# A change to a kernel

A Trainium2 kernel in Tile. Each change is traced through the code before it is run; then its result is given, and at the end why.

## The inputs

From the reference program:

~~~python
D_MODEL = 1024
BATCH = 1
SEQ = 256
DEPTH = 1
RET_HEADS = 4
RET_V_DIM = D_MODEL // 2 // RET_HEADS
RET_QK_DIM = RET_V_DIM // 2
RET_CHUNK = 128
ATT_HEAD_DIM = 64
ATT_HEADS = D_MODEL // 2 // ATT_HEAD_DIM
DILATED_CONFIGS = ((128, 1), (512, 4), (2048, 16))
N_EXPERTS = 16
EC_CAPACITY_FACTOR = 2
D_FF_EXPERT = 2048
RET_QK_W = RET_HEADS * RET_QK_DIM
RET_V_W = RET_HEADS * RET_V_DIM
ATT_W = ATT_HEADS * ATT_HEAD_DIM
MIX_WIDTH = RET_V_W + ATT_W
IN_PROJ_WIDTH = 2 * RET_QK_W + 2 * RET_V_W + 3 * ATT_W
RMS_EPS = 1e-6
GN_EPS = 1e-5
MASK_VALUE = -1e30
DEPTH_2 = 2
POOL_GROUPS = 4
POOL_GROUP_DIM = 128
POOL_WIDTH = POOL_GROUPS * POOL_GROUP_DIM
POOL_WINDOWS = (2, 4, 8, 16)
LRU_HEADS = 10
LRU_HEAD_DIM = 128
LRU_WIDTH = LRU_HEADS * LRU_HEAD_DIM
CONV_WIDTH = 4
LRU_C = 8.0
D_FF = 2816
EPS = 1e-6
IN_WIDTH = POOL_WIDTH + 2 * LRU_WIDTH + 2 * D_MODEL
_drawn_inputs = setup_inputs
def setup_inputs(seed=0):
    out = dict(first_inputs(seed))
    for name, value in second_inputs(seed + 1).items():
        if name != "x":
            out[name + "_2"] = value
    return out
def setup_inputs(seed=0):
    import zlib
    import numpy as np
    out = dict(_drawn_inputs(seed))
    spreads = {}
    factors = {'g_pre_mix': 3.035,
     'g_post_ffn': 8.0,
     'norm_ffn1_2': 5.054,
     'norm_mix_2': 3.944,
     'pool_b_2': 51.052,
     'conv_b_2': 3.479,
     'lru_b_a_2': 49.927,
     'lru_b_x_2': 38.147,
     'norm_ffn2_2': 5.966,
     'final_norm_2': 8.734}
    for name, (base, spread) in spreads.items():
        noise = np.random.default_rng([zlib.crc32(name.encode()), seed]).standard_normal(out[name].shape)
        drawn = base * np.exp(spread * noise) if base else spread * noise
        out[name] = __import__('jax').numpy.asarray(drawn.astype(out[name].dtype))
    for name, factor in factors.items():
        out[name] = (out[name] * factor).astype(out[name].dtype)
    return out
~~~

## The kernel

This version passes the check below. Parts that the changes do not touch are left out, as marked.

~~~python
import math
from contextlib import ExitStack
import concourse.bass as bass
import concourse.tile as tile
from concourse import mybir
from concourse.masks import make_identity
F32 = mybir.dt.float32
F32R = mybir.dt.float32r
I32 = mybir.dt.int32
AF = mybir.ActivationFunctionType
OP = mybir.AluOpType
AX = mybir.AxisListType
PSUM = bass.MemoryType.PSUM
P = 128
D = 1024
KT = 8
S = 256
RA, RB = 4, 4
RATE = 0.5
PM = 4
# ... lines 21 to 23 left out
def half(n):
    return slice(n * 512, (n + 1) * 512)
def tok(t):
    return slice(t * P, (t + 1) * P)
class K:
    def __init__(s, ctx, tc):
        s.ctx, s.tc, s.nc = ctx, tc, tc.nc
        s.cp = ctx.enter_context(tc.tile_pool(name="const", bufs=1))
# ... lines 32 to 38 stand in the diff
        s.mhalf = s.cp.tile([P, 1], F32, name="mhalf")
        s.nc.vector.memset(s.mhalf, -0.5)
    def unit(s, view, t=None):
        if t is None:
            t = s.ring.tile([P, 2048], F32, tag="w", name="w")
        if len(view.shape) == 4:
            t = t.rearrange("p (a b c) -> p a b c", a=view.shape[1], b=view.shape[2])
        elif len(view.shape) == 3:
            a, b = view.shape[1:]
            t = t[:, : a * b].rearrange("p (a b) -> p a b", a=a)
        else:
            t = t[:, : view.shape[1]]
        for i in range(view.shape[1]) if len(view.shape) == 4 else (slice(None),):
            s.udma = s.nc.sync.dma_start(t[:, i], view[:, i])
        if s.front:
            s.queue(s.udma, s.front)
            s.front = None
        return t
    def block(s, view):
        s.nblock += 1
        sh = view.shape
        if s.nblock % 3 == 0 and s.nblock < 18 or s.nblock > 18:
            h = sh[1] // 2
            return [s.unit(view[:, i * h:(i + 1) * h]) for i in range(2)]
        t = s.ringb.tile([P, 4096], F32, tag="w", name="w")
        if len(sh) == 3:
            t = t.rearrange("p (a b) -> p a b", a=sh[1])
        s.udma = s.nc.sync.dma_start(t, view)
# ... lines 67 to 77 stand in the diff
        t = s.wp.tile([P, 2, n], F32R, tag="w", name="hl")
        if len(shape) == 3:
            t = t.rearrange("p i (a b) -> p i a b", a=shape[1])
        a = s.nc.scalar.activation(t[:, 0], src, AF.Copy)
        b = (eng or s.nc.vector).tensor_tensor(t[:, 1], src, t[:, 0].bitcast(F32), OP.subtract)
        if s.after:
            for i, j in zip((a, b), s.after):
                s.queue(i, j)
        s.parts = (a, b)
        return t[:, 0], t[:, 1]
    def queue(s, ins, behind):
        s.tc.add_manual_dep(ins.ins, behind.ins.name, mybir.DependencyInfo(mybir.DependencyClass.NoSync, mybir.DependencyReason.DATA))
    def mm3(s, out, st, mv, start, stop):
# ... lines 91 to 94 left out
        if s.behind:
            s.queue(a, s.behind)
    def bank(s, tag, shape=(512,)):
        return s.ps.tile([P, *shape], F32, tag=tag, name=tag, bufs=4 if tag == "acc" else 2)
    def accs(s):
        return [[s.bank("acc") for n in range(2)] for t in range(2)]
    def tokmm(s, acc, st, w, first, last, ts=(0, 1), ns=(0, 1)):
        for n in ns:
            for t in ts:
                s.mm3(acc[t][n], (st[0][:, tok(t)], st[1][:, tok(t)]), (w[0][:, half(n)], w[1][:, half(n)]), first, last)
    def finish(s, acc, t, pairs, a, b):
# ... lines 106 to 136 left out
        V = s.nc.vector
# ... lines 138 to 148 left out
    def load_rows(s, group, eng):
        rows = s.pd.tile([P, P], F32, tag="rows", name="rows", bufs=2)
        r = 0
        for _, v in group:
            yield rows, eng.dma_start(rows[r:r + v.shape[0], :], v)
            r += v.shape[0]
    def cols(s, group, rows, name):
        nc = s.nc
        res = {}
        n = sum(v.shape[0] for _, v in group)
        pt = s.bank("tr")
        nc.tensor.transpose(pt[:, :n], rows[:n, :], s.ident[:n, :n])
# ... lines 161 to 163 left out
        for k, v in group:
            res[k] = c[:, r:r + v.shape[0]]
            r += v.shape[0]
        res["all"] = c
        return res
    def consts(s):
        nc = s.nc
        V = nc.vector
        N = 2 * S
        di = s.tmp(I32)
        nc.gpsimd.iota(di.rearrange("p (t j) -> p t j", t=2), pattern=[[-P, 2], [1, S]], base=0, channel_multiplier=-1)
        d = s.tmp()
        V.tensor_copy(d, di)
        r12 = s.pe.tile([P, 2048], F32, tag="yg", name="r12")[:, :2 * N].rearrange("p (a n) -> p a n", a=2)
        dl = s.pa.tile([P, 2, N], F32, tag="dl", name="dl")
        s.r1, s.r2, s.dist, s.lnn = r12[:, 0, :], r12[:, 1, :], dl[:, 0, :], dl[:, 1, :]
# ... lines 180 to 185 stand in the diff
            mi = s.tmp(I32)
            V.tensor_scalar(mi, di, b, None, OP.bitwise_and)
            mf = s.tmp()
            V.tensor_copy(mf, mi)
            V.scalar_tensor_tensor(n, mf, 0.0, n, OP.is_equal, OP.add)
        V.tensor_scalar(s.lnn, n, 0.0, -1e30, OP.is_equal, OP.mult)
        for c in (2.0, 3.0):
            q = s.tmp()
            V.tensor_scalar(q, n, c, math.log(c), OP.is_equal, OP.mult)
            V.tensor_tensor(s.lnn, s.lnn, q, OP.add)
    def tmp(s, dt=F32):
        return s.pd.tile([P, 512], dt, tag="tmp", name="tmp", bufs=6)
    def ada(s, I, i, u):
        return s.block(I["w_ada"][0, u * 512:(u + 1) * 512, i * D:(i + 1) * D].rearrange("(a p) n -> p a n", p=P))
    def mod_bank(s, I, i):
        pt = s.bank("up")
        for u in range(2):
            w = s.ada(I, i, u)
            for a in range(4):
                for n in range(2):
                    r = 32 * (2 * (a % 2) + n)
                    k = 4 * u + a
                    s.nc.tensor.matmul(pt[r:r + 32, :], s.cb[:, k, :], w[a // 2][:, a % 2, half(n)], start=k < 2, stop=k > 5)
        m = s.tmp()
        s.nc.vector.tensor_copy(m, pt)
        return m
    def mod_cols(s, I, i):
        V = s.nc.vector
        m = s.mod_bank(I, i)
        tp = s.bank("tr", (4, P))
        for j in range(4):
            s.nc.tensor.transpose(tp[:, j, :], m[:, tok(j)], s.ident)
        mc = s.sm.tile([P, 2, 4], F32, tag="mc", name="mc", bufs=4)
        v = tp.rearrange("p j (a n r) -> p a n j r", a=2, n=2)[:, :, :, :, 0]
        V.tensor_tensor(mc, s.bada[:, 8 * i:8 * i + 8].rearrange("p (n j) -> p n j", n=2), v[:, 0], OP.add)
        V.tensor_tensor(mc, mc, v[:, 1], OP.add)
        return mc.rearrange("p n j -> p (n j)")
    def pieces(s, src):
        sh = list(src.shape)
        if len(sh) == 3:
            m = 512 // sh[2]
            vs = [src[:, i:i + m, :] for i in range(0, sh[1], m)]
        else:
            vs = [src[:, i:i + 512] for i in range(0, sh[1], 512)]
        res = []
        for v in vs:
            t = s.wp.tile([P, 2, 512], F32R, tag="w", name="hl")
            if len(sh) == 3:
                t = t.rearrange("p i (a b) -> p i a b", a=v.shape[1])
            s.nc.scalar.activation(t[:, 0], v, AF.Copy)
            s.npiece += 1
            eng = s.nc.gpsimd if s.npiece % PM == 0 else s.nc.vector
# ... lines 238 to 266 stand in the diff
        xn = s.pa.tile([P, D], F32, tag="xn", name="xn", bufs=2)
        ss = s.sm.tile([P, 3], F32, tag="ss", name="ss")[:, :2]
        for n in range(2):
            nc.scalar.activation(xn[:, half(n)], x[:, t, half(n)], AF.Square, accum_out=ss[:, n:n + 1])
        y, q = s.rstd(ss, D, 1e-6)
        for n in range(2):
            nc.vector.tensor_scalar(xn[:, half(n)], x[:, t, half(n)], y, q, OP.mult, OP.mult)
        return xn
    def residual(s, t, x, src, g, y):
        nc = s.nc
        p = s.pa.tile([P, D], F32, tag="xn", name="p", bufs=2)
        for n in range(2):
            nc.vector.tensor_tensor(p[:, half(n)], src[n], g[:, half(n)], OP.mult)
        for n in range(2):
            nc.vector.scalar_tensor_tensor(x[:, t, half(n)], p[:, half(n)], y, x[:, t, half(n)], OP.mult, OP.add)
    def rms(s, src, out=None, behind=None):
        ss = s.sm.tile([P, 3], F32, tag="ss", name="ss")[:, :len(src)]
        junk = s.tmp()
        for n, i in enumerate(src):
            s.nc.scalar.activation(junk[:, :i.shape[1]], i, AF.Square, accum_out=ss[:, n:n + 1])
        y, q = s.rstd(ss, D, 1e-6, behind)
        out = y if out is None else out
        s.nc.vector.tensor_tensor(out, y, q, OP.mult)
        return out
    def first(s, I, mid):
        nc, tc = s.nc, s.tc
        V, A, G, T = nc.vector, nc.scalar, nc.gpsimd, nc.tensor
        pa, pd, pe, sm = s.pa, s.pd, s.pe, s.sm
        x = s.cp.tile([P, 2, D], F32, name="x")
        rows = s.rows
        for t in range(2):
            nc.sync.dma_start(x[:, t, :], I["x"][0, tok(t), :])
        group = [(n, rows(I[n])) for n in ("c", "g_pre_mix", "g_pre_ffn", "b_ada")]
        c0 = s.cols(group, [r for r, _ in s.load_rows(group, A)][0], "cols0")
        s.bada = c0["b_ada"]
        lg = sm.tile([P, 8], F32, name="lg", bufs=1)
        for i, n in enumerate(("ret_decay_fwd", "ret_decay_bwd")):
            A.dma_start(lg[:, 4 * i:4 * i + 4], s.bcast(I[n], 4))
        wr = sm.tile([P, KT, 16], F32, name="wr", bufs=1)
        A.dma_start(wr.rearrange("p (q r) e -> p q (r e)", r=4), I["w_router"][0].rearrange("(q p r) e -> p q (r e)", p=P, r=4))
        sc = s.sc = sm.tile([P, KT], F32, name="sc", bufs=1)
        A.activation(sc, c0["c"], AF.Silu)
        s.cb = sm.tile([P, KT, 32], F32, name="cb", bufs=1, tag="cb")
# ... lines 310 to 315 stand in the diff
        for hf in range(4):
            for r in range(4):
                T.matmul(pt[32 * hf:32 * hf + 32, r, :], fourth[:, r, :], v[:, hf, :], start=True, stop=True)
        fcol = sm.tile([P, 4, 14], F32, name="fcol", bufs=1)
        V.tensor_copy(fcol, pt)
        s.fcol = fcol.rearrange("p r k -> p k r")
        xn = [s.norm_rows(t, x) for t in range(2)]
        xT = []
        for k in range(0, KT, 2):
            pt = s.bank("acc", (2, S))
            for j in range(2):
                for t in range(2):
                    T.transpose(pt[:, j, tok(t)], xn[t][:, tok(k + j)], s.ident)
            xT.append(pt)
        sc_m = s.mod_cols(I, 1)
        am = sm.tile([P, KT], F32, name="am", bufs=1)
        V.scalar_tensor_tensor(am, sc_m, 1.0, c0["g_pre_mix"], OP.add, OP.mult)
        NH = S + 2
        hx = [pd.tile([P, KT * NH], F32R, tag=n, name=n) for n in ("hh", "hl")]
        h = [i.rearrange("p (k n) -> p k n", k=KT) for i in hx]
        for k in range(KT):
            src = xT[k // 2][:, k % 2, :]
            A.activation(h[0][:, k, :S], src, AF.Identity, scale=am[:, k:k + 1])
            V.scalar_tensor_tensor(h[1][:, k, :S], src, am[:, k:k + 1], h[0][:, k, :S].bitcast(F32), OP.mult, OP.subtract)
        t4 = lambda tag, sh: pa.tile([P, *sh], F32, tag=tag, name=tag)
        aq, ak, av = t4("aq", (4, S)), t4("ak", (4, S)), t4("av", (2, 512))
        rqk, rv, rg = t4("rqk", (4, S)), t4("rv", (2, 512)), t4("rg", (4, S))
        wv = I["w_in"][0].rearrange("(k p) f -> p k f", p=P)
        wide = lambda c: s.block(wv[:, :, c * 512:(c + 1) * 512])
        us = {}
        def chan(c, j, n):
# ... lines 347 to 350 left out
            for q in range(2):
                w, = s.pieces(us[c // 2][q][:, :, o:o + P])
                for k in range(4):
                    kk = 4 * q + k
                    s.mm3(pt, (w[0][:, k, :], w[1][:, k, :]), (h[0][:, kk, :n], h[1][:, kk, :n]), kk == 0, kk == KT - 1)
            return pt
        us = {c: wide(c) for c in (5, 3, 4)}
        pts = [s.bank("up") for t in range(2)]
        for q in range(2):
            for i, w in enumerate(s.pieces(us[5][q])):
                k = 4 * q + i
                for t in range(2):
                    s.mm3(pts[t], (h[0][:, k, tok(t)], h[1][:, k, tok(t)]), (w[0][:, 0, :], w[1][:, 0, :]), k == 0, k == KT - 1)
        for t in range(2):
            A.activation(av[:, t, :], pts[t], AF.Copy)
        for c, dst in ((6, aq), (8, ak)):
            for j in range(2):
                A.activation(dst[:, j, :], chan(c, j, S), AF.Copy)
        s.consts()
        a, e, z, z2, p, q = [sm.tile([P, 8], F32, name=f"lt{i}", bufs=1) for i in range(6)]
        V.tensor_scalar(a, lg, -1.0, None, OP.mult)
        V.tensor_tensor(a, a, lg, OP.min)
        A.activation(e, a, AF.Exp)
        s.log1p(p, e, z, z2, q)
        V.scalar_tensor_tensor(lg, lg, 0.0, p, OP.min, OP.subtract)
        dk = pe.tile([P, 2048], F32, tag="dk", name="dk").rearrange("p (h n) -> p h n", h=4)
        for hd in range(4):
            V.tensor_scalar(dk[:, hd, :], s.r1, lg[:, hd:hd + 1], None, OP.mult)
            V.scalar_tensor_tensor(dk[:, hd, :], s.r2, lg[:, 4 + hd:5 + hd], dk[:, hd, :], OP.mult, OP.add)
            A.activation(dk[:, hd, :], dk[:, hd, :], AF.Exp)
        sh_m = s.mod_cols(I, 0)
        shb = sm.tile([P, KT, 32], F32, name="shb", bufs=1, tag="cb")
        V.tensor_copy(shb, sh_m[:, :, None].to_broadcast([P, KT, 32]))
        A.activation(h[0][:, :, S:], sh_m[:, :, None].to_broadcast([P, KT, 2]), AF.Copy)
        V.tensor_tensor(h[1][:, :, S:], sh_m[:, :, None].to_broadcast([P, KT, 2]), h[0][:, :, S:].bitcast(F32), OP.subtract)
        def shift(c):
            pt = s.bank("tr", (S,))
            for k in range(KT):
                for n in range(2):
                    r = 32 * (2 * (k % 2) + n)
                    o = (c[n] % 2) * S
                    T.matmul(pt[r:r + 32, :], shb[:, k, :], us[c[n] // 2][k // 4][:, k % 4, o:o + S], start=k < 2, stop=k > 5)
            m = s.tmp()[:, :S]
            V.tensor_copy(m, pt)
            tp = s.bank("tr", (2, P))
            for j in range(2):
                T.transpose(tp[:, j, :], m[:, tok(j)], s.ident)
            b = sm.tile([P, 2, 2], F32, tag="shc", name="shc", bufs=2)
            v = tp.rearrange("p j (a n r) -> p a n j r", a=2, n=2)[:, :, :, :, 0]
# ... lines 400 to 403 left out
        for n, dst in enumerate((aq, ak)):
            for j in range(2):
                V.tensor_scalar(dst[:, j, :], dst[:, j, :], bq[:, n, j:j + 1], None, OP.add)
        bv = shift((10, 11)).rearrange("p n j -> p (n j)")
        ya = pa.tile([P, 4, S], F32, tag="ya", name="ya")
        att = {}
        def att_a(p):
            pts = [s.bank("acc") for i in range(2)]
            for t in range(2):
                for i in range(2):
                    r = slice(64 * i, 64 * i + 64)
# ... lines 415 to 432 left out
        def att_b(p):
            for i in range(2):
                w = att[p][i]
                tp = s.bank("tr", (2, S))
# ... lines 437 to 461 left out
        def ret_v(hd, v):
            tp = s.bank("tr", (2, P))
# ... lines 464 to 466 left out
        def ret_b(hd):
            py = s.bank("acc", (2, P))
            pr = prs[hd].rearrange("p (s t) -> p s t", s=2)
            for t in range(2):
                for st in range(2):
                    T.matmul(py[:, t, :], pr[:, st, tok(t)], rv[:, st, tok(hd)], start=st == 0, stop=st == 1)
# ... lines 473 to 476 left out
            A.activation(ysb[:, :, tok(hd)], py, AF.Copy)
        v8, y8, q8 = [sm.tile([P, 8], F32, name=n, bufs=1) for n in ("v8", "y8", "q8")]
        def ret_n(hd):
            c = slice(2 * hd, 2 * hd + 4)
            V.tensor_scalar(v8[:, c], mv[:, c, 1], 1e-5, None, OP.add)
            G.tensor_tensor(y8[:, c], v8[:, c], s.mhalf.to_broadcast([P, 4]), OP.pow)
# ... lines 483 to 486 left out
            for d in (hd, hd + 1):
                for t in range(2):
                    o = ysb[:, t, tok(d)]
                    i = 2 * d + t
                    V.tensor_scalar(o, o, mv[:, i, 0:1], y8[:, i:i + 1], OP.subtract, OP.mult)
        def ret_y(hd):
            pt = s.bank("tr")[:, :S]
            for t in range(2):
                T.transpose(pt[:, tok(t)], ysb[:, t, tok(hd)], s.ident)
            f = rg[:, hd, :]
            V.tensor_tensor(f, pt, f, OP.mult)
            A.activation(y[0][:, hd, :], f, AF.Copy)
            V.tensor_tensor(y[1][:, hd, :], f, y[0][:, hd, :].bitcast(F32), OP.subtract)
# ... lines 500 to 513 stand in the diff
                5: [(att_a, 3), (att_c, 1)], 6: [(att_b, 2)], 7: [(att_c, 2)], 8: [(att_b, 3), (ret_a, 0)], 9: [(att_c, 3), (ret_a, 1)],
                10: [(ret_v, 0), (ret_v, 1)], 11: [(ret_b, 0)], 12: [(ret_v, 2), (ret_v, 3), (ret_b, 1)],
                13: [(ret_b, 2), (ret_n, 0)], 14: [(ret_b, 3)], 15: [(ret_n, 2)]}
        att_a(0)
        for n, c in enumerate((7, 9, 0, 1, 2, 3, 4, 5)):
            for j in range(2):
                i = 2 * n + j
                pt = chan(c, j, NH)
                sca = 0.125 if c == 1 else 1.0
                b = sm.tile([P, 1], F32, tag="bcol", name="bcol", bufs=4)
                A.activation(b, pt[:, S:S + 1], AF.Copy, scale=sca)
                if c in (2, 3):
                    rvt[2 * (c - 2) + j] = dst = s.tmp()[:, :S]
                else:
                    dst = {7: aq[:, 2 + j, :], 9: ak[:, 2 + j, :], 0: rqk[:, j, :], 1: rqk[:, 2 + j, :],
                           4: rg[:, j, :], 5: rg[:, 2 + j, :]}[c]
                A.activation(dst, pt[:, :S], AF.Silu if c in (4, 5) else AF.Identity, bias=b, scale=sca)
# ... lines 531 to 533 left out
                if i == 5:
                    gm = yg[:, D:]
                    nc.sync.dma_start(gm, s.bcast(I["g_post_mix"], D))
                    s.mod_sum_rows(accm[2], gm)
                if i == 9:
                    bf = s.mod_sum_cols(3, accm[3])
                if i == 13:
                    sc_f = s.mod_sum_cols(4, accm[4])
                    af = sm.tile([P, KT], F32, name="af", bufs=1)
                    V.scalar_tensor_tensor(af.rearrange("p (q r) -> p q r", r=4), sc_f, 1.0, s.fcol[:, :2, :], OP.add, OP.mult)
                    bf = bf.rearrange("p q r -> p (q r)")
# ... lines 545 to 550 left out
        for c in (1, 0):
            wu[2 * c], wu[2 * c + 1] = s.block(I["w_out"][0, c * 512:(c + 1) * 512, :].rearrange("(j p) n -> p j n", p=P))
        y = [pd.tile([P, KT * NH], F32R, tag=n, name="y" + n)[:, :KT * S].rearrange("p (k n) -> p k n", k=KT) for n in ("hh", "hl")]
        acc = s.accs()
        def mmo(k, ws, first, last, ts=(0, 1)):
            for n in range(2):
                for t in ts:
                    s.mm3(acc[t][n], (y[0][:, k, tok(t)], y[1][:, k, tok(t)]), ws[n], first, last)
        for c in (2, 3):
            for j in range(2):
                k = 2 * c + j
                A.activation(y[0][:, k, :], ya[:, k - 4, :], AF.Copy)
                G.tensor_tensor(y[1][:, k, :], ya[:, k - 4, :], y[0][:, k, :].bitcast(F32), OP.subtract)
# ... lines 564 to 566 left out
        pt = s.bank("up", (16,))
        wrs = sm.tile([P, 16], F32, name="wrs", bufs=1)
        V.tensor_reduce(wrs, wr.rearrange("p k e -> p e k"), AX.X, OP.add)
        T.matmul(pt, one, wrs, start=True, stop=True)
# ... lines 571 to 573 left out
        G.iota(io, pattern=[[1, 32]], base=1, channel_multiplier=0)
        iof = sm.tile([P, 1, 32], F32, name="iof", bufs=1)
        V.tensor_copy(iof[:, 0, :], io)
        ne = 16
        ones = s.tmp()[:ne, :S]
        V.memset(ones, 1.0)
        ret_y(3)
# ... lines 581 to 600 stand in the diff
        def logits(t):
            xT = [s.tmp().rearrange("p (j t) -> p j t", j=4) for hf in range(2)]
            for hf in range(2):
                pt = s.bank("acc", (4, P))
                for j in range(4):
                    T.transpose(pt[:, j, :], s.quads(x[:, t, :], 4 * hf + j), s.ident)
                if hf:
                    V.tensor_copy(xT[hf], pt)
                else:
                    A.activation(xT[hf], pt, AF.Copy)
            pl = s.bank("up", (ne,))
            for k in range(KT):
                T.matmul(pl, xT[k // 4][:, k % 4, :], awr[:, k, :], start=k == 0, stop=k == KT - 1)
            y2[t] = s.rms([x[:, t, half(n)] for n in range(2)])
            V.scalar_tensor_tensor(lt[:, t, :], pl, y2[t], bwr, OP.mult, OP.add)
            V.tensor_reduce(mx[:, t:t + 1], lt[:, t, :], AX.X, OP.max, negate=True)
# ... lines 617 to 703 stand in the diff
            y = s.rms([i for i, _ in src], yx[:, t:t + 1], s.pin)
            for n, (i, o) in enumerate(src):
                a = V.tensor_tensor(i, i, s.gf[:, o], OP.mult)
                if s.pin and n:
                    s.queue(a, s.pin)
            def add():
                for i in range(2):
                    o = x[:, t, half(i)]
                    s.pin = V.scalar_tensor_tensor(o, bank[i], y, o, OP.mult, OP.add)
                    if t:
                        s.queue(s.pin, s.xs)
            return add
        return x, end
# ... lines 717 to 731 stand in the diff
            for q in range(2):
# ... lines 733 to 738 stand in the diff
                        k = 4 * q + r
                        xk = xe[k // 2][:, k % 2, ec] if e else x0[:, k, :]
                        for g in range(4):
                            col = u[2 * r + g // 2].rearrange("p (c a j) -> p a c j", a=2, j=4)[:, g % 2]
                            T.matmul(gu[i][32 * g:32 * g + 32, :], xk, col, start=k == 0, stop=k == KT - 1)
            h = s.tmp()
            A.activation(h, gu[0], AF.Silu)
            if e == 1:
                steps = later()
                ye, s.gf = next(steps)
            elif e == 2:
                next(steps)
            elif e:
                mid()
            if e:
                for t in range(2):
                    fin(t)
            V.tensor_tensor(h, h, gu[1], OP.mult)
            pt = s.bank("tr", (4, P))
            hj = h.rearrange("p (c j) -> p j c", j=4)
            for j in range(4):
# ... lines 760 to 765 stand in the diff
                    for n in range(2):
                        T.matmul(py[t][n], s.ident, ye[t][:, half(n)], start=True, stop=False)
# ... lines 768 to 791 stand in the diff
                res = [([], py[t]) for t in range(2)]
                for t in range(2):
                    for n in range(2):
                        r = slice(64 * n, 64 * n + 64)
                        T.matmul(py[t][n], gT[r, tok(t)], pr[r, :], start=False, stop=True)
                        res[t][0].append((py[t][n], half(n)))
            def fin(t, e=e, gT=gT, pr=pr):
                for n in range(2):
                    pt = s.bank("tr")
                    r = slice(64 * n, 64 * n + 64)
                    T.matmul(pt, gT[r, tok(t)], pr[r, :], start=True, stop=True)
                    if e == 0:
                        V.tensor_copy(ye[t][:, half(n)], pt)
                    else:
                        V.tensor_tensor(ye[t][:, half(n)], ye[t][:, half(n)], pt, OP.add)
        return res
    def open2(s):
        ctx, tc = s.ctx, s.tc
        s.wp = ctx.enter_context(tc.tile_pool(name="wp", bufs=9, reuse_waits="tile"))
        s.sm = ctx.enter_context(tc.tile_pool(name="small", bufs=3, reuse_waits="tile"))
        s.hp = ctx.enter_context(tc.tile_pool(name="hp", bufs=1, reuse_waits="tile"))
        s.mp = ctx.enter_context(tc.tile_pool(name="mp", bufs=1, reuse_waits="tile"))
    def work(s, tag, shape=(S,), dt=F32):
        bufs = {"a": 10, "e": 10, "v": 4, "th": 2, "uc": 5, "gw": 4, "t": 1, "ug": 1, "gs": 2, "vs": 2}[tag]
        return s.mp.tile([P, *shape], dt, tag=tag, name=tag, bufs=bufs)
    def hilo(s, src):
        hi, lo = s.work("a", dt=F32R), s.work("e", dt=F32R)
        s.hi = s.nc.scalar.activation(hi, src, AF.Copy)
        s.nc.vector.tensor_tensor(lo, src, hi.bitcast(F32), OP.subtract)
# ... lines 821 to 823 left out
    def norm(s, t, x, upd, g, xn=None, both=False):
        nc = s.nc
        if xn is None:
            xn = s.hp.tile([P, D], F32, tag="xn", name="xn", bufs=1)
# ... lines 828 to 845 left out
    def cols_h(s, t, n, xn, h, behind=None):
        nc = s.nc
        pt = s.bank("tr", (4, P))
# ... lines 849 to 855 left out
    def boundary(s, x, end, upd, stage):
# ... lines 857 to 862 left out
        xn = s.norm(0, x, upd, g)
# ... lines 864 to 881 left out
        pt = s.bank("up", (2, S))
        stage.head(0, pt, 0, 14)
        xn = s.norm(1, x, upd, g)
# ... lines 885 to 887 left out
        stage.after = s.cols_h(1, 1, xn, h, s.mm)
# ... lines 889 to 891 left out
        pt = s.bank("up", (2, S))
# ... lines 893 to 913 left out
        V = nc.vector
# ... lines 915 to 925 left out
class FFN:
# ... lines 927 to 937 left out
        self.us, self.w0 = self.units(0), [[], []]
# ... lines 939 to 958 left out
        pt = s.bank("tr", (2, P))
# ... lines 960 to 965 left out
    def up(self, c):
        s, nc = self.s, self.s.nc
        us = self.units(c)
# ... lines 969 to 986 left out
        self.acc = s.accs()
# ... lines 988 to 1003 left out
class Mixer:
# ... lines 1005 to 1012 left out
        s, V = self.s, self.s.nc.vector
        self.h = h
        self.w0 = [self.gw(c) for c in range(2)]
# ... lines 1016 to 1032 left out
    def proj(self, u, j, eng=None):
        pt = self.s.bank("up")[:, :S]
        self.s.chanmm(pt, self.s.split(u[:, :, tok(j)], eng), self.h)
        return pt
    def pool_tile(self, u, j, gi):
        s = self.s
        V, A, G = s.nc.vector, s.nc.scalar, s.nc.gpsimd
        W = 2 << gi
        pt = self.proj(u, j)
        up = s.work("uc", (16 + S,))
# ... lines 1043 to 1045 left out
        for b in range(gi + 1):
            nx = s.work("uc", (16 + S,))
            sh = 1 << b
# ... lines 1049 to 1058 left out
        V, po = s.nc.vector, self.po[gi]
# ... lines 1060 to 1065 left out
        pt = self.proj(u, j)
# ... lines 1067 to 1069 left out
    def conv(self, hd):
        s = self.s
        V, A = s.nc.vector, s.nc.scalar
# ... lines 1073 to 1080 left out
        for src, o, eng in ((g, gs, s.nc.gpsimd), (v, vs, V)):
# ... lines 1082 to 1084 left out
    def gates(self, hd):
        s = self.s
        V, A = s.nc.vector, s.nc.scalar
# ... lines 1088 to 1098 left out
        self.exp = A.activation(aa, th[:, 0, :], AF.Exp, scale=col(self.l4), bias=col(self.l4))
# ... lines 1100 to 1117 left out
        pt = s.bank("up", (2, S))
# ... lines 1119 to 1125 left out
    def run(self):
        s, nc, H = self.s, self.s.nc, self.H
        V, A, G = nc.vector, nc.scalar, nc.gpsimd
# ... lines 1129 to 1148 left out
        s.after = None
        for c in range(5):
# ... lines 1151 to 1171 left out
            if c == 0:
                acc = s.accs()
# ... lines 1174 to 1204 left out
        acc = s.accs()
# ... lines 1206 to 1227 left out
        def turn(c):
            tp = s.bank("tr", (2, S))
# ... lines 1230 to 1253 left out
def launch(tc, I, out):
    nc = tc.nc
    with ExitStack() as ctx:
# ... lines 1257 to 1264 left out
        with ExitStack() as c1:
            s.c1, s.c0 = c1, ExitStack()
            s.pd = c1.enter_context(tc.tile_pool(name="pd", bufs=1))
            s.sm = c1.enter_context(tc.tile_pool(name="small1", bufs=4))
            s.pa = c1.enter_context(tc.tile_pool(name="pa", bufs=1))
            s.ringb = s.c0.enter_context(tc.tile_pool(name="ringb", bufs=RB))
            s.pe = s.c0.enter_context(tc.tile_pool(name="pe", bufs=1))
            s.wp = s.c0.enter_context(tc.tile_pool(name="wpa", bufs=4))
# ... lines 1273 to 1289 left out
            mid = lambda: next(step, None)
# ... lines 1291 to 1335 left out
~~~

## The check

Each version is built for the chip and then run in the instruction-level simulator with its race detector on. The run must end, and the outputs must be finite and agree with the reference within bounds. A version can fail by a data race, a semaphore race, a deadlock, NaN or inf, wrong values, a read of memory that it has not written, or a refusal by the build. The simulator fills memory that was never written with NaN and refuses most reads of bytes that still belong to an earlier tile. Tile gives a tile its slot at its first write; tiles of one tag take their slots in the order in which the code first writes them, while other ready work may be reordered; a deadlock over slots is found when the kernel is built.

## Change 1, to the kernel above

~~~diff
--- before.py
+++ after.py
@@ -32,7 +32,7 @@
         s.ring = ctx.enter_context(tc.tile_pool(name="ring", bufs=RA))
         s.ringb = None
         s.after = s.behind = s.front = s.pin = None
-        s.nblock = s.npiece = 0
+        s.nblock = s.npiece = s.nx = 0
         s.ps = ctx.enter_context(tc.tile_pool(name="ps", bufs=2, space=PSUM))
         s.ident = s.cp.tile([P, P], F32, name="ident")
         make_identity(tc.nc, s.ident)
@@ -67,11 +67,12 @@
         h = sh[1] // 2
         return [t[:, :h], t[:, h:]]
     def xblock(s, v, cut=1):
-        t = s.ringx.tile([P, 8192], F32, tag="w", name="w")
-        m = 8192 // cut
+        s.nx += 1
+        t = (s.ringx if s.nx % 3 else s.ringy).tile([P, 8192], F32, tag="w", name="w")[:, :v.shape[1]]
+        m = v.shape[1] // cut
         for i in range(cut):
             s.udma = s.nc.sync.dma_start(t[:, i * m:(i + 1) * m], v[:, i * m:(i + 1) * m])
-        return [t[:, i:i + 1024] for i in range(0, 8192, 1024)]
+        return [t[:, i:i + 1024] for i in range(0, v.shape[1], 1024)]
     def split(s, src, eng=None):
         shape = list(src.shape)
         n = math.prod(shape[1:])
@@ -180,6 +181,8 @@
         V.tensor_scalar(s.r1, d, 0.0, None, OP.max)
         V.tensor_scalar(s.r2, d, -1.0, 0.0, OP.mult, OP.max)
         V.tensor_tensor(s.dist, s.r1, s.r2, OP.add)
+        s.early = s.sm.tile([P, P], F32, name="early", bufs=1)
+        V.tensor_scalar(s.early, s.r2[:, :P], 0.0, None, OP.is_gt)
         n = s.tmp()
         V.tensor_scalar(n, s.dist, 64.0, None, OP.is_le)
         for b in (3, 15):
@@ -238,29 +241,35 @@
             eng.tensor_tensor(t[:, 1], v, t[:, 0].bitcast(F32), OP.subtract)
             res.append((t[:, 0], t[:, 1]))
         return res
-    def mod_row(s, I, i, acc, eng):
-        s.nc.gpsimd.memset(acc, 0.0)
-        eng.dma_start(acc[0:1, :], I["b_ada"][0:1, i * D:(i + 1) * D])
-    def mod_unit(s, w, u, acc, first):
-        for a in range(2):
-            c = s.sc[:, 2 * u + a:2 * u + a + 1]
-            if first and u + a == 0:
-                s.nc.vector.tensor_scalar(acc, w[:, a, :], c, None, OP.mult)
-            else:
-                s.nc.vector.scalar_tensor_tensor(acc, w[:, a, :], c, acc, OP.mult, OP.add)
-    def mod_sum_cols(s, i, acc):
-        pt = s.bank("acc", (KT, 2))
-        for k in range(KT):
-            s.nc.tensor.matmul(pt[:, k, :], s.quads(acc, k), s.one[:, :2], start=True, stop=True)
+    def mod_half(s, w, u, m, bias=None):
+        V = s.nc.vector
+        pt = s.bank("up")
+        for a in range(4):
+            for n in range(2):
+                r = 32 * (2 * (a % 2) + n)
+                s.nc.tensor.matmul(pt[r:r + 32, :], s.cb[:, 4 * u + a, :], w[a // 2][:, a % 2, half(n)], start=a < 2, stop=a > 1)
+        if u:
+            V.tensor_tensor(m, pt, m, OP.add)
+        elif bias is not None:
+            V.tensor_tensor(m, pt, bias, OP.add)
+        else:
+            V.tensor_copy(m, pt)
+    def mod_sum_cols(s, i, m):
+        V = s.nc.vector
+        tp = s.bank("tr", (4, P))
+        for r in range(4):
+            s.nc.tensor.transpose(tp[:, r, :], m.rearrange("p (c r) -> p r c", r=4)[:, r, :], s.ident)
         mc = s.sm.tile([P, 2, 4], F32, tag="mc", name="mc", bufs=4)
-        s.nc.vector.tensor_tensor(mc, s.fcol[:, 2 + 2 * i:4 + 2 * i, :], pt.rearrange("p (q r) o -> p q r o", r=4)[:, :, :, 0], OP.add)
+        v = tp.rearrange("p j (a n r) -> p a n j r", a=2, n=2)[:, :, :, :, 0]
+        V.tensor_tensor(mc, s.fcol[:, 2 + 2 * i:4 + 2 * i, :], v[:, 0], OP.add)
+        V.tensor_tensor(mc, mc, v[:, 1], OP.add)
         return mc
     def quads(s, ap, k):
         return ap.rearrange("p (q c r) -> p q r c", r=4, c=P)[:, k // 4, k % 4, :]
-    def mod_sum_rows(s, acc, out):
+    def mod_sum_rows(s, m, out):
         for n in range(2):
             pt = s.bank("acc")
-            s.nc.tensor.matmul(pt, s.one, acc[:, half(n)], start=True, stop=True)
+            s.nc.tensor.matmul(pt, s.sel[:, n, :], m, start=True, stop=True)
             s.nc.vector.tensor_tensor(out[:, half(n)], pt, out[:, half(n)], OP.mult)
     def norm_rows(s, t, x):
         nc = s.nc
@@ -310,6 +319,14 @@
         V.tensor_copy(s.cb, sc[:, :, None].to_broadcast([P, KT, 32]))
         one = s.one = sm.tile([P, P], F32, name="one", bufs=1)
         V.memset(one, 1.0)
+        s.sel = sm.tile([P, 2, P], F32, name="sel", bufs=1)
+        nc.gpsimd.memset(s.sel, 0.0)
+        for r in range(4):
+            nc.gpsimd.memset(s.sel[32 * r:32 * r + 1, r % 2, :], 1.0)
+        bias2 = sm.tile([P, 512], F32, name="bias2", bufs=1)
+        nc.gpsimd.memset(bias2, 0.0)
+        for n in range(2):
+            A.dma_start(bias2[32 * n:32 * n + 1, :], I["b_ada"][0:1, 2 * D + 512 * n:2 * D + 512 * n + 512])
         pt = s.bank("tr", (4, 14))
         v = c0["all"][:, 16:72].rearrange("p (k h) -> p h k", h=4)
         fourth = s.ident.rearrange("p (c r) -> p r c", r=4)
@@ -500,14 +517,13 @@
         gm = af = bf = awr = bwr = None
         accm = {}
         def mod_step(i):
-            j, u = 2 + i // 4, i % 4
-            if u == 0:
-                accm[j] = t4("av", (D,)) if j == 5 else pa.tile([P, D], F32, tag="xn", name="macc", bufs=2)
-                if j == 2:
-                    s.mod_row(I, j, accm[j], A)
-            if u % 2 == 0:
-                accm["w"] = s.ada(I, j, u // 2)
-            s.mod_unit(accm["w"][u % 2], u, accm[j], j > 2)
+            j, u = 2 + i // 4, i % 4 // 2
+            if i % 4 == 0:
+                accm[j] = t4("av", (512,)) if j == 5 else pa.tile([P, 512], F32, tag="xn", name="m", bufs=2)
+            if i % 2 == 0:
+                accm["w"] = s.ada(I, j, u)
+            else:
+                s.mod_half(accm["w"], u, accm[j], bias2 if j == 2 else None)
         rvt = {}
         bias = lambda pt, sc: (lambda b: A.activation(b, pt[:, S:S + 1], AF.Copy, scale=sc))
         side = {0: [], 1: [(att_a, 1)], 2: [(att_b, 0)], 3: [(att_a, 2), (att_c, 0)], 4: [(att_b, 1)],
@@ -581,20 +597,28 @@
         for k in range(2):
             mmo(k, s.pieces(wu[0][:, k, :]), False, False)
         ws = [s.pieces(wu[1][:, k, :]) for k in range(2)]
-        ex0 = []
-        def extra(*tiles):
+        w0 = {}
+        s.last0 = None
+        def next_dma():
+            if s.last0:
+                s.queue(s.udma, s.last0)
+            s.last0 = s.udma
+        def extra(v, o, *tiles):
+            us = []
             for pool, tag, m, n in tiles:
-                u = pool.tile([P, m], F32, tag=tag, name="wx", bufs=n)
-                o = sum(i.shape[1] for i in ex0)
-                s.udma = nc.sync.dma_start(u, s.rows_x(I, "w_down_e", 0, 0)[:, o:o + m])
-                ex0.append(u)
+                u = pool.tile([P, m if m != 2048 else KT * NH], F32, tag=tag, name="wx", bufs=n)[:, :m]
+                s.udma = nc.sync.dma_start(u, v[:, o:o + m])
+                next_dma()
+                o += m
+                us.append(u)
+            return us
         t1 = lambda tag: (pa, tag, 1024, 1)
-        extra(*[t1(i) for i in ("aq", "ak", "rqk", "rv")])
+        rows0 = lambda n, b: s.rows_x(I, n, 0, b)
+        up1 = extra(rows0("w_up_e", 1), 4096, *[t1(i) for i in ("aq", "ak", "rqk")])
         lt = sm.tile([P, 2, ne], F32, name="lt", bufs=1)
         aff = sm.tile([P, 2, ne], F32, name="aff", bufs=1)
         mx = sm.tile([P, 2], F32, tag="mx", name="mx")
         ssum = sm.tile([P, 2], F32, tag="sme", name="sme")
-        pa_t = s.bank("tr")
         y2 = [None, None]
         def to_x(t):
             s.residual(t, x, acc[t], gm, s.rms(acc[t]))
@@ -617,87 +641,119 @@
             s.exp = A.activation(aff[:, t, :], lt[:, t, :], AF.Exp, bias=mx[:, t:t + 1], accum_out=ssum[:, t:t + 1])
             V.reciprocal(ssum[:, t:t + 1], ssum[:, t:t + 1])
             V.tensor_scalar(aff[:, t, :], aff[:, t, :], ssum[:, t:t + 1], None, OP.mult)
-            T.transpose(pa_t[:ne, tok(t)], aff[:, t, :], s.ident)
         for t in range(2):
             for k in range(2):
                 mmo(2 + k, ws[k], False, k == 1, (t,))
             to_x(t)
         s.c0.close()
-        s.ringx = s.c1.enter_context(s.tc.tile_pool(name="ringx", bufs=3, reuse_waits="tile"))
-        w0 = [s.xblock(s.rows_x(I, n, 0, 0)) for n in ("w_gate_e", "w_up_e")]
+        s.ringx = s.c1.enter_context(s.tc.tile_pool(name="ringx", bufs=2, reuse_waits="tile"))
+        s.ringy = s.c1.enter_context(s.tc.tile_pool(name="ringy", bufs=1, reuse_waits="tile"))
+        for n in ("w_gate_e", "w_up_e"):
+            w0[n, 0] = s.xblock(rows0(n, 0))
+            next_dma()
+        up1 += extra(rows0("w_up_e", 1), 7168, t1("rv"))
+        v = rows0("w_gate_e", 1)
+        us = []
+        for j in range(0, 8192, 2048):
+            us.append(s.unit(v[:, j:j + 2048]))
+            next_dma()
+        w0["w_gate_e", 1] = us
+        dn1 = extra(rows0("w_down_e", 1), 0, t1("ya"))
+        w0["w_up_e", 1] = extra(rows0("w_up_e", 1), 0, (pd, "hh", 2048, 1), (pd, "hl", 2048, 1)) + up1
+        w0["w_down_e", 0] = s.xblock(rows0("w_down_e", 0))
+        next_dma()
+        xn2, tmp2 = (pa, "xn", 1024, 2), (pd, "tmp", 512, 6)
+        dn1 += extra(rows0("w_down_e", 1), 1024, xn2, xn2, tmp2, tmp2)
         for t in range(2):
             logits(t)
-        flat = lambda i: pd.tile([P, KT * NH], F32R, tag=i, name="x" + i)[:, :2 * D].rearrange("p (t d) -> p t d", t=2)
-        xh, xl = flat("hh"), flat("hl")
-        xs = [pa.tile([P, D], F32, tag="xn", name="xs", bufs=2) for t in range(2)]
-        for n in range(2):
-            for t in range(2):
-                o = half(n)
-                s.queue(A.activation(xs[t][:, o], x[:, t, o], AF.Identity, scale=y2[t]), s.exp)
-                A.activation(xh[:, t, o], xs[t][:, o], AF.Copy)
-                G.tensor_tensor(xl[:, t, o], xs[t][:, o], xh[:, t, o].bitcast(F32), OP.subtract)
-        at = pa_t[:ne, :S]
-        wk = s.tmp()[:ne, :S]
-        m8 = sm.tile([P, 8], F32, tag="m8", name="m8", bufs=1)[:ne]
-        for i in range(4):
-            V.max(m8, wk if i else at)
-            V.match_replace(wk, m8, wk if i else at, -1.0)
-        V.tensor_scalar(wk, wk, -1.0, None, OP.is_equal)
-        ce = s.tmp()[:ne, :S]
-        V.tensor_tensor_scan(ce, ones, wk, 0.0, OP.mult, OP.add)
-        V.tensor_tensor(ce, ce, wk, OP.mult)
-        pt = s.bank("tr")
+        bc = s.bank("tr")[:, :S]
         for t in range(2):
-            T.transpose(pt[:, t * ne:(t + 1) * ne], ce[:, t * P:(t + 1) * P], s.ident[:ne, :ne])
-        pos = pt[:, :2 * ne].rearrange("p (t e o) -> p t e o", t=2, o=1)
+            T.matmul(bc[:, tok(t)], aff[:, t, 0:1].to_broadcast([P, P]), s.ident, start=True, stop=True)
+        cnt = sm.tile([P, 2, 3], F32, name="cnt", bufs=1)
+        rank = sm.tile([P, 2], F32, name="rank", bufs=1)
+        junk = s.tmp()
+        sl0 = sm.tile([P, 2, 32], F32, name="sl0", bufs=1)
+        gts0 = sm.tile([P, 2, 32], F32, name="gts0", bufs=1)
+        x0 = sm.tile([P, KT, 32], F32, name="x0", bufs=1, tag="cb")
+        for t in range(2):
+            a0 = aff[:, t, 0:1]
+            jk = lambda i: junk[:, i * P:(i + 1) * P]
+            V.scalar_tensor_tensor(jk(0), bc[:, tok(t)], a0, s.early, OP.is_equal, OP.mult, accum_out=cnt[:, t, 0:1])
+            for i in range(2):
+                V.scalar_tensor_tensor(jk(1 + i), bc[:, tok(i)], a0, one, OP.is_ge if t > i else OP.is_gt, OP.mult, accum_out=cnt[:, t, 1 + i:2 + i])
+        V.tensor_tensor(rank, cnt[:, :, 0], cnt[:, :, 1], OP.add)
+        V.scalar_tensor_tensor(rank, rank, 1.0, cnt[:, :, 2], OP.add, OP.add)
+        for t in range(2):
+            V.tensor_scalar(sl0[:, t], iof[:, 0], rank[:, t:t + 1], y2[t], OP.is_equal, OP.mult)
+        for t in range(2):
+            V.tensor_scalar(gts0[:, t], iof[:, 0], rank[:, t:t + 1], aff[:, t, 0:1], OP.is_equal, OP.mult)
         gts = pa.tile([P, 2, ne, 32], F32, tag="rg", name="gts")
         sall = pa.tile([P, 2, ne, 32], F32R, tag="dl", name="sall")
-        x0 = sm.tile([P, KT, 32], F32, name="x0", bufs=1, tag="cb")
-        for e in (slice(0, 1), slice(1, ne)):
+        xe, xs, ces = [], [], []
+        def gather0(k):
+            pt = s.bank("tr")[:, :32]
             for t in range(2):
-                sh = [P, e.stop - e.start, 32]
-                V.tensor_tensor(sall[:, t, e], pos[:, t, e].to_broadcast(sh), iof.to_broadcast(sh), OP.is_equal)
-        for t in range(2):
-            G.tensor_tensor(gts[:, t], sall[:, t].bitcast(F32), aff[:, t, :, None].to_broadcast([P, ne, 32]), OP.mult)
-        xe = []
-        def gather(k, n, pt, dst):
+                T.matmul(pt, s.quads(x[:, t, :], k), sl0[:, t], start=t == 0, stop=t == 1)
+            A.activation(x0[:, k, :], pt, AF.Identity, scale=af[:, k:k + 1], bias=bf[:, k:k + 1])
+        def choose():
+            at = s.bank("acc")[:ne, :S]
             for t in range(2):
-                sl = sall[:, t, :n].rearrange("p e c -> p (e c)")
-                T.matmul(pt, s.quads(xh[:, t, :], k), sl, start=t == 0, stop=False)
-                T.matmul(pt, s.quads(xl[:, t, :], k), sl, start=False, stop=t == 1)
-            s.xev = V.tensor_scalar(dst, pt, af[:, k:k + 1], bf[:, k:k + 1], OP.mult, OP.add)
-        def gather0(k):
-            gather(k, 1, s.bank("tr")[:, :32], x0[:, k, :])
+                T.transpose(at[:, tok(t)], aff[:, t, :], s.ident)
+            wk = s.tmp()[:ne, :S]
+            m8 = sm.tile([P, 8], F32, tag="m8", name="m8", bufs=1)[:ne]
+            for i in range(4):
+                V.max(m8, wk if i else at)
+                V.match_replace(wk, m8, wk if i else at, -1.0)
+            V.tensor_scalar(wk, wk, -1.0, None, OP.is_equal)
+            ce = s.tmp()[:ne, :S]
+            V.tensor_tensor_scan(ce, ones, wk, 0.0, OP.mult, OP.add)
+            V.tensor_tensor(ce, ce, wk, OP.mult)
+            ces.append(ce)
+        def spread():
+            pt = s.bank("tr")
+            for t in range(2):
+                T.transpose(pt[:, t * ne:(t + 1) * ne], ces[0][:, t * P:(t + 1) * P], s.ident[:ne, :ne])
+            pos = pt[:, :2 * ne].rearrange("p (t e o) -> p t e o", t=2, o=1)
+            flat = lambda i: pd.tile([P, KT * NH], F32R, tag=i, name="x" + i)[:, :2 * D].rearrange("p (t d) -> p t d", t=2)
+            xs.extend(flat(i) for i in ("hh", "hl"))
+            sh = [P, ne, 32]
+            for t in range(2):
+                V.tensor_tensor(sall[:, t], pos[:, t].to_broadcast(sh), iof.to_broadcast(sh), OP.is_equal)
+                G.tensor_tensor(gts[:, t], sall[:, t].bitcast(F32), aff[:, t, :, None].to_broadcast(sh), OP.mult)
+            for n in range(2):
+                for t in range(2):
+                    o = half(n)
+                    A.activation(xs[0][:, t, o], x[:, t, o], AF.Identity, scale=y2[t])
+                    V.scalar_tensor_tensor(xs[1][:, t, o], x[:, t, o], y2[t], xs[0][:, t, o].bitcast(F32), OP.mult, OP.subtract)
         def gathers(k):
             if not xe:
                 xe.extend(t4(n, (2, 512)) for n in ("aq", "ak", "rqk", "rv"))
-            gather(k, ne, s.bank("acc"), xe[k // 2][:, k % 2, :])
+            pt = s.bank("acc")
+            for t in range(2):
+                sl = sall[:, t].rearrange("p e c -> p (e c)")
+                for i in range(2):
+                    T.matmul(pt, s.quads(xs[i][:, t, :], k), sl, start=t + i == 0, stop=t + i == 2)
+            V.tensor_scalar(xe[k // 2][:, k % 2, :], pt, af[:, k:k + 1], bf[:, k:k + 1], OP.mult, OP.add)
         def later():
             row = pa.tile([P, D], F32, tag="xn", name="row", bufs=2)
             s.queue(nc.sync.dma_start(row[0:1, :], I["b_ada"][0:1, 5 * D:]), s.udma)
             s.queue(nc.sync.dma_start(row[32:33, :], I["g_post_ffn"]), s.udma)
             gf = t4("ya", (D,))
-            yield [flat(n)[:, t, :].bitcast(F32) for t, n in enumerate(("hh", "hl"))], gf
+            yield [pd.tile([P, KT * NH], F32, tag=n, name="y" + n)[:, :D] for n in ("hh", "hl")], gf
             for n in range(2):
                 pt = s.bank("tr")
                 T.matmul(pt, one[32:33, :], row[32:33, half(n)], start=True, stop=True)
                 V.tensor_copy(gf[:, half(n)], pt)
                 pt = s.bank("tr")
-                T.matmul(pt, one, accm[5][:, half(n)], start=True, stop=False)
+                T.matmul(pt, s.sel[:, n, :], accm[5], start=True, stop=False)
                 T.matmul(pt, one[0:1, :], row[0:1, half(n)], start=False, stop=True)
                 V.tensor_tensor(gf[:, half(n)], pt, gf[:, half(n)], OP.mult)
             yield
         def first_expert(w, b):
-            if w == "w_down_e" and b == 0:
-                extra(t1("ya"), *[(pa, "xn", 1024, 2)] * 2, *[(pd, "tmp", 512, 6)] * 2)
-                return [u[:, i:i + 512] for u in ex0 for i in range(0, u.shape[1], 512)]
-            if b == 0:
-                return w0[w == "w_up_e"]
-            v = s.rows_x(I, w, 0, b)
-            if w == "w_gate_e":
-                return [u[:, i:i + 1024] for u in [s.unit(v[:, j:j + 2048]) for j in range(0, 8192, 2048)] for i in (0, 1024)]
-            return s.xblock(v)
-        ye = s.experts(I, x0, xe, gts, gather0, gathers, later, mid, first_expert)
+            if (w, b) in w0:
+                return w0[w, b]
+            return dn1 + s.xblock(rows0(w, b)[:, 4096:])
+        ye = s.experts(I, x0, xe, gts, gts0, gather0, gathers, choose, spread, later, mid, first_expert)
         yx = s.cp.tile([P, 2], F32, name="yx")
         def end(t):
             src, bank = ye[t]
@@ -717,15 +773,15 @@
     def rows_x(s, I, w, e, b):
         n = 1024 if w == "w_down_e" else 512
         return I[w][0, e, n * b:n * b + n, :].rearrange("(p r) f -> p (r f)", p=P)
-    def experts(s, I, x0, xe, gts, gather0, gathers, later, mid, first_expert):
+    def experts(s, I, x0, xe, gts, gts0, gather0, gathers, choose, spread, later, mid, first_expert):
         nc = s.nc
         V, A, T = nc.vector, nc.scalar, nc.tensor
         pa = s.pa
         NE = gts.shape[2]
         def load(w, e, b):
-            if e == 0:
-                return first_expert(w, b)
-            return s.xblock(s.rows_x(I, w, e, b), 4 if e == NE - 1 and w == "w_down_e" and b else 1)
+            us = first_expert(w, b) if e == 0 else s.xblock(s.rows_x(I, w, e, b), 4 if e == NE - 1 and w == "w_down_e" and b else 1)
+            m = 512 if w == "w_down_e" else 1024
+            return [u[:, i:i + m] for u in us for i in range(0, u.shape[1], m)]
         for e in range(NE):
             ec = slice(e * 32, e * 32 + 32)
             gu = [s.bank("acc") for _ in range(2)]
@@ -733,6 +789,8 @@
                 if e == 0:
                     for k in range(4 * q, 4 * q + 4):
                         gather0(k)
+                    if q:
+                        choose()
                 for i, w in enumerate(("w_gate_e", "w_up_e")):
                     u = load(w, e, q)
                     for r in range(4):
@@ -760,6 +818,8 @@
                 T.transpose(pt[:, j, :], hj[:, j, :], s.ident)
             ht = s.tmp().rearrange("p (j c) -> p j c", j=4)
             A.activation(ht, pt, AF.Copy)
+            if e == 0:
+                spread()
             if e == NE - 1:
                 py = s.accs()
                 for t in range(2):
@@ -768,24 +828,21 @@
             pt = s.bank("tr")
             for t in range(2):
                 gr = s.sm.tile([P, 4, 32], F32, tag="gr", name="gr", bufs=2)
-                a = V.tensor_copy(gr, gts[:, t, e:e + 1, :].to_broadcast([P, 4, 32]))
-                if e == 0:
-                    s.queue(a, s.xev)
+                V.tensor_copy(gr, (gts[:, t, e:e + 1, :] if e else gts0[:, t:t + 1, :]).to_broadcast([P, 4, 32]))
                 T.transpose(pt[:, tok(t)], gr.rearrange("p a b -> p (a b)"), s.ident)
             gT = s.sm.tile([P, S], F32, tag="gT", name="gT", bufs=2)
             A.activation(gT, pt[:, :S], AF.Copy)
             dn = s.bank("up")
             for b in range(2):
                 u = load("w_down_e", e, b)
-                w = [i[:, n:n + 512] for i in u for n in (0, 512)] if u[0].shape[1] == 1024 else u
                 for j in range(8):
                     g = 2 * b + j // 4
                     for n in range(2):
                         r = 64 * n + 32 * (j % 2)
-                        T.matmul(dn[r:r + 32, :], ht[:, j % 4, 32 * g:32 * g + 32], w[2 * j + n], start=b == 0 and j < 2, stop=b == 1 and j > 5)
-                if e + b == 0:
-                    for k in range(KT):
-                        gathers(k)
+                        T.matmul(dn[r:r + 32, :], ht[:, j % 4, 32 * g:32 * g + 32], u[2 * j + n], start=b == 0 and j < 2, stop=b == 1 and j > 5)
+            if e == 0:
+                for k in range(KT):
+                    gathers(k)
             pr = pa.tile([P, 512], F32, tag="xn", name="pr", bufs=2)
             V.tensor_copy(pr, dn)
             if e == NE - 1:
~~~

### Trace

1. The hunks, in order.
 - `s.nx` counter. `xblock` takes every third block from a new pool `ringy`, sizes the view by `v.shape[1]`.
 - `s.early` [128,128] in `sm`, from `s.r2`.
 - `mod_row`/`mod_unit` give way to `mod_half`: eight matmuls into an "up" bank with stationary `s.cb[:, 4 * u + a, :]`. `mod_sum_cols` now transposes into a "tr" bank, `mod_sum_rows` uses `s.sel`.
 - `s.sel` and `bias2` are built with gpsimd memsets and DMAs.
 - `mod_step`: one half per two steps, tiles of 512 in tags "xn" and "av".
 - Weight prefetch through `extra(v, o, *tiles)` in tags aq, ak, rqk, rv, ya, hh, hl, xn, tmp, chained by `next_dma`.
 - Router: expert 0 gets rank counts, `sl0`, `gts0`; top-k moves to `choose`, the selection to `spread`; gathers move behind expert 0's down projection.
 - `experts`/`load` slice units to 512 or 1024.

2. `xblock`. The first blocks have nx = 1, 2, 3: gate 0 and up 0 in `ringx` (2 slots), down 0 in `ringy`. nx = 4 is expert 0's down b=1 with 4096 columns, in `ringx`. The pools hold 2 + 1 slots of 32 KiB, the same as the old 3. `load` cuts 8192 columns to 16 pieces of 512 for down, indices `2 * j + n` up to 15. Closed by `m = 512 if w == "w_down_e" else 1024`.

3. `mod_half` arithmetic. a=0..3, n=0..1, r = 0, 32, 64, 96. Each quadrant gets two matmuls: a=0 or 1 with start, a=2 or 3 with stop. By the Trainium skill's PSUM page, a `first_mm` clears only the bank × quadrants written, so four groups open in one bank stay apart. u=0 copies, or adds `bias2`; u=1 adds `m`. One PSUM input per vector instruction. Bias rows 0 and 32 match n = 0 and 1 of even a. `s.sel[:, n]` has ones at rows 32r with r % 2 == n, so it sums the two partial rows of half n. The values are right if the operands hold what their names say.

4. Who holds the bytes of `s.cb` when `mod_half` reads it? The write: `s.cb = sm.tile([P, KT, 32], F32, name="cb", bufs=1, tag="cb")`, then `V.tensor_copy(s.cb, sc...)`. The old readers were `mod_bank` calls: `s.mod_cols(I, 1)` and `s.mod_cols(I, 0)`. Right after the second comes `shb = sm.tile([P, KT, 32], F32, name="shb", bufs=1, tag="cb")` and `V.tensor_copy(shb, ...)`. Same pool, same tag, one slot. The replaced `mod_unit` read `s.sc[:, 2 * u + a:...]`, a tile with its own slot, so the passing kernel never touched `s.cb` after `shb`.
 In the new kernel `mod_step` is defined after `shb` and the shift calls, and its odd steps issue `matmul(..., s.cb[:, 4 * u + a, :], ...)`. Its call is in left-out lines of the projection loop, but `accm[2]` is consumed at i == 5, `accm[3]` at i == 9, `accm[4]` at i == 13, so the calls lie after `shb` in the code. No hunk refills `s.cb` or renames the tag of `shb`.

5. What does the slot rule make of that? A tile's release depends on all its accessors, including the late `mod_half` matmuls. `shb` gets the slot at its first write, so `V.tensor_copy(shb, ...)` must wait for the last read of `s.cb`, i.e. the j=5, u=1 matmuls. Could those matmuls be pulled ahead of `shb`, as ready work may be reordered?
 - The odd steps run i = 1, 3, ..., 15: j=2 (u 0, 1), j=3, j=4, j=5. Each needs an "up" bank; that tag has 2 buffers, first written in code order, freed when the vector add or copy into `accm[j]` has run.
 - j=4's `m` is the third `m` tile of tag "xn", after `accm[2]` and `accm[3]`; it needs the slot of one of them, so `mod_sum_rows(accm[2], gm)` or `mod_sum_cols(3, accm[3])`.
 - j=5's `m` is `t4("av", (512,))`, in the single slot of `av`. `av` is attention's value tensor, and its slot frees only after the attention steps have read it.
 - Attention needs `aq` and `ak` after `V.tensor_scalar(dst[:, j, :], dst[:, j, :], bq[:, n, j:j + 1], ...)`, and `bq` comes from `shift`, whose matmuls use `shb[:, k, :]` as stationary.
 The j=5, u=0 copy `V.tensor_copy(m, pt)` writes `av`'s slot; so it waits on attention, hence on `shb`.

6. Does the last `s.cb` read itself wait for that copy? The u=1 matmuls write their own "up" bank and do not read `m`, so not directly. A second path is needed. `shift` also takes "tr" banks (`pt = s.bank("tr", (S,))`) with 2 buffers in code order. Its first matmul cannot write without `shb`, so all later "tr" banks stand behind it. `mod_sum_cols(3, ...)` at i == 9 now opens with `tp = s.bank("tr", (4, P))`, so it cannot run before `shift`, and it is the last reader of `accm[3]`. Whether that blocks j=5 depends on more:
 - `xn` slots: `accm[2]`, `accm[3]`, `accm[4]`. `accm[4]` needs only the slot of one of the two before it; the release of `accm[2]`'s goes through "acc" banks in `mod_sum_rows`, that of `accm[3]`'s through `mod_sum_cols(3, ...)`. "acc" banks are also first written in code order, and `att_a(0)` and `att_a(1)` take them before i == 5; `att_a` works on `aq` after the `bq` add, which needs `shb`.
 - So `accm[4]`'s first write waits for `mod_sum_cols(3, ...)`, which cannot run before `shift`, or for `mod_sum_rows(accm[2])`, whose "acc" banks stand behind `att_a`'s, which stand behind `shift`, which stands behind `shb`.
 - Without that write, the "up" bank of j=4, u=0 never frees. j=4, u=1 takes the other buffer, and j=5's banks, later in tag order, get none. The j=5 matmuls read `s.cb`.
 The cycle closes: `shb` write → last `s.cb` read → "up" bank → `accm[4]` → `mod_sum_rows` "acc" bank → `att_a` → `bq` → `shift` → `shb` write. The line `side = {0: [], 1: [(att_a, 1)], ...` confirms `att_a(1)` before step 5.

7. A second taker of the slot: `x0 = sm.tile([P, KT, 32], F32, name="x0", bufs=1, tag="cb")`. It follows the last `mod_half`, so it adds no fault of its own.

8. Rank of expert 0. `bc` broadcasts the affinity of token j along the partitions; `early` is 1 where j < p. For t=1, i=0 `is_ge` counts ties of earlier tokens, for i = t `is_gt` with `early` for ties, for t=0, i=1 `is_gt`. rank = 1 + larger + earlier ties, against `iof` 1..32. Right.

9. `gathers`: t + i runs 0, 1, 1, 2, so one start and one stop. `spread` writes hh/hl after expert 0's up matmuls have read the prefetched columns. The ya + xn + xn + tmp + tmp columns are 1024·3 + 512·2 = 4096, plus `xblock` on 4096 more: 8192. `w0["w_up_e", 1]` gives 2048·2 + 1024·3 + 1024 = 8192. Offsets 4096 and 7168 match. These close.

10. Space: the `small1` growth is near 4 KiB (early 512, bias2 2048, sel 1024, and small ones). The total cannot be formed from the printed lines.

11. Weighing. The prefetch and ranking work out. The fault is the tag "cb": `mod_half` revives `s.cb` after `shb` has claimed its only slot. The cycle over slots does not depend on a schedule, because the tag orders are fixed by the code. It is met at the build, before any run could show a stale read. The forecast is a deadlock over slots, with a read of another tile's data as the less likely form.

Verdict before the run: it deadlocks (chance of passing: 4 in 100).

### Result

The version deadlocked.

~~~text
DeadlockException: Deadlock detected!
Tile shb_566 (needed by I-567, InstTensorCopy from kernel.py::400) is waiting for a slot of tag 'cb' of pool 'small1' (bufs=1); all of that tag's slots are held by cb_108.
Tile up_1244 (needed by I-1245, InstMatmult from kernel.py::250) is waiting for a slot of tag 'up' (without tag= or offset=, a tile's tag is its name) of pool 'ps' (bufs=2); all of that tag's slots are held by up_1145, up_1209.
Tile w_1419 (needed by I-1420, InstDMACopy from kernel.py::66) is waiting for a slot of tag 'w' (without tag= or offset=, a tile's tag is its name) of pool 'ringb' (bufs=4); all of that tag's slots are held by w_1183, w_1383, w_250, w_252.
Tile w_1624 (needed by I-1625, InstDMACopy from kernel.py::52) is waiting for a slot of tag 'w' (without tag= or offset=, a tile's tag is its name) of pool 'ring' (bufs=4); all of that tag's slots are held by w_1313, w_1315, w_246, w_248.
Tile wx_1802 (needed by I-1803, InstDMACopy from kernel.py::610) is waiting for a slot of tag 'aq' of pool 'pa' (bufs=1); all of that tag's slots are held by aq_240.
Tile hl_1385 (needed by I-1386, InstActivation from kernel.py::238) is waiting for a slot of tag 'w' of pool 'wpa' (bufs=4); all of that tag's slots are held by hl_1279, hl_1294, hl_1326, hl_1341.
If the tiles on a line above must be live at the same time, raise bufs= for their tag or give some of them another tag.
  line 1389, in kernel: with tile.TileContext(nc) as tc:
~~~

## Trying a fix

Steps 4 to 6 found it: `shb_566` waits at tag `cb` on `cb_108`, and `up_1244` waits behind `up_1145` and `up_1209`. `shb` must leave that tag. A rotating `tmp` slot costs no space; `x0` may stay in `cb`, since it follows the last `mod_half`.

~~~diff
--- before.py
+++ after.py
@@ -397,5 +397,5 @@
             A.activation(dk[:, hd, :], dk[:, hd, :], AF.Exp)
         sh_m = s.mod_cols(I, 0)
-        shb = sm.tile([P, KT, 32], F32, name="shb", bufs=1, tag="cb")
+        shb = s.tmp()[:, :KT * 32].rearrange("p (k n) -> p k n", k=KT)
         V.tensor_copy(shb, sh_m[:, :, None].to_broadcast([P, KT, 32]))
         A.activation(h[0][:, :, S:], sh_m[:, :, None].to_broadcast([P, KT, 2]), AF.Copy)
~~~

`shb` no longer waits for `s.cb`, so `shift`, `att_a` and the later banks can proceed. It takes 256 of the 512 columns of one of six `tmp` slots until the last `shift`; the `m` tiles there need only the others. No pool grows. The remaining risk is a fault the deadlock hid: the space of the new `small1` tiles, the moved router, or a race in the prefetches. A pass is more likely than not. Chance of passing: 72 in 100.

The patched version passed the check.

The pass confirms the cause and the forecast: with `shb` in a `tmp` slot the deadlock is gone, and none of the hidden faults that the forecast feared showed; the patched version was not run on a chip. The patch cures the fault and keeps all of the change. It gives up one of six `tmp` slots until the last `shift`. That `x0` may stay in `cb` rests partly on the left-out calls of `mod_step`.

## Why change 1 failed

The rule is the slot rule of the check: a tile of a tag with `bufs=1` is first written only after the last use of the tile before it. So no work that this use waits for may need the later tile. Before the change `mod_unit` read `s.sc`, which has its own slot, so the last reader of `s.cb` came in `s.mod_cols(I, 0)`, before `shb` was written.

On a chip. The build stops while the instructions are being ordered, so no program exists and nothing reaches a chip.

The trace in hindsight. The forecast was right. Step 4 decided it, with step 5 giving the slot rule. Step 6 is likely false where it lets the banks of j=4, u=0 and u=1 fill "up" and a bank of j=5 find none. The message puts the write of `up_1244` at line 250, the matmul of `mod_half`. The names `up_1209` and `up_1244` are 35 apart, while two `mod_half` calls are separated by the eight matmuls of the first and, if `mod_step` runs once per `chan`, by two `chan` calls of eight `mm3` each; the gap of 15 from `hl_1279` to `hl_1294` fits four `mm3` of three matmuls. So `up_1209` is likely a bank of `chan`, and the message lists no wait on tag "xn" either. The link through `accm[4]` is thus unconfirmed. The calls of `mod_step` and the bank of `chan` stand in left-out lines, so which tiles fill "up" could not be traced. The pass of the patched version, which changes only where `shb` lives, supports the closings on ranks and prefetch counts in steps 8 and 9, and shows that the space, which step 10 left open, suffices.

To carry over. When a change makes later code read an older tile again, list the later tiles of the same pool and tag, and check that none that must wait for its slot (with `bufs=1`, each of them) is needed by work the late read waits for.
